# A change to a kernel

A Trainium2 kernel in raw Bass. Each change is traced through the code before it is run; then its result is given, and at the end why.

## The inputs

From the reference program:

~~~python
D_MODEL = 1024
BATCH = 1
SEQ = 512
DEPTH = 1
POOL_WINDOWS = (2, 4, 8, 16)
POOL_GROUPS = 4
POOL_GROUP_DIM = 128
POOL_WIDTH = POOL_GROUPS * POOL_GROUP_DIM
ATTN_HEADS = 8
ATTN_HEAD_DIM = 128
ATTN_WIDTH = ATTN_HEADS * ATTN_HEAD_DIM
KV_DIM = ATTN_HEAD_DIM
IDX_HEADS = 4
IDX_DIM = 64
TOPK_MAX = 256
Q_BLOCK = 128
N_BUCKETS = 32
MAX_DISTANCE = 128
N_MEM = 256
MEM_HEADS = 4
MEM_HEAD_DIM = 128
MEM_WIDTH = MEM_HEADS * MEM_HEAD_DIM
D_FF = -(-8 * D_MODEL // (3 * 256)) * 256
EPS = 1e-6
IN_SPLITS = (POOL_WIDTH, ATTN_WIDTH, KV_DIM, KV_DIM, IDX_HEADS * IDX_DIM, IDX_DIM, IDX_HEADS, D_MODEL, D_MODEL)
IN_WIDTH = sum(IN_SPLITS)
DEPTH_2 = 2
HEAD_DIM = 64
ATTN_WIDTH_2 = D_MODEL
N_Q_HEADS = ATTN_WIDTH_2 // HEAD_DIM
N_KV_HEADS = N_Q_HEADS // 4
Q_PER_KV = N_Q_HEADS // N_KV_HEADS
KV_WIDTH = N_KV_HEADS * HEAD_DIM
WINDOW = 128
ATTN_BLOCK = 128
D_INNER = D_MODEL
SSM_HEAD_DIM = 64
N_SSM_HEADS = D_INNER // SSM_HEAD_DIM
N_SSM_GROUPS = 2
D_STATE = 128
def setup_inputs(seed=0):
    out = dict(first_inputs(seed))
    for name, value in second_inputs(seed + 1).items():
        if name != "x":
            out[name + "_2"] = value
    return out
def setup_inputs(seed=0):
    import zlib
    import numpy as np
    out = dict(_drawn_inputs(seed))
    spreads = {}
    factors = {'norm_mix_post': 3.158,
     'pool_scale': 2.955,
     'norm_mem_pre': 3.69,
     'norm_mem_post': 3.562,
     'norm_ffn_pre': 3.335,
     'norm_ffn_post': 4.828,
     'conv_b_2': 7.653,
     'd_skip_2': 3.964,
     'ssm_norm_w_2': 24.552,
     'sinks_2': 4.912}
    for name, (base, spread) in spreads.items():
        noise = np.random.default_rng([zlib.crc32(name.encode()), seed]).standard_normal(out[name].shape)
        drawn = base * np.exp(spread * noise) if base else spread * noise
        out[name] = __import__('jax').numpy.asarray(drawn.astype(out[name].dtype))
    for name, factor in factors.items():
        out[name] = (out[name] * factor).astype(out[name].dtype)
    return out
~~~

## The kernel

This version passes the check below. Parts that the changes do not touch are left out, as marked.

~~~python
from contextlib import ExitStack
import numpy as np
import concourse.bass as bass
from concourse import mybir
F32 = mybir.dt.float32
F32R = mybir.dt.float32r
I32 = mybir.dt.int32
ALU = mybir.AluOpType
ACT = mybir.ActivationFunctionType
AX = mybir.AxisListType.X
P = 128
T = 512
NT = T // P
D = 1024
KD = D // P
BLOCKS = 8
RING = 4
# ... lines 18 to 28 left out
C_ID, C_ONE, C_CAUS, C_TRIL, C_DIST, C_HOT, C_INV, C_SLOPE = 0, 128, 256, 384, 512, 896, 1280, 1344
# ... lines 30 to 33 left out
L_CW, L_CB, L_SKIP, L_NORM, L_LNG, L_LNB, L_SINK, L_DTB, L_ALOG, L_N = 0, 48, 60, 68, 76, 84, 92, 108, 109, 110
class Signal:
    def __init__(self, sem, step=1):
        self.sem, self.step, self.n, self.at = sem, step, 0, {}
    def add(self, *key):
        self.n += self.step
        assert self.at.setdefault(key, self.n) == self.n, key
        return self.sem, self.step
    def __call__(self, *key):
        return self.sem, self.at.get(key, 1)
class Counting:
    def nothing(self, *a, **k):
        return self
    matmul = transpose = activation = tensor_tensor = tensor_scalar = scalar_tensor_tensor = nothing
# ... lines 48 to 54 stand in the diff
    "unit_hi", "unit_split",
    "unit_read", "tile", "total", "spread", "turned", "scores", "values", "rows", "chunk",
    "hi", "squared", "rstd", "copied", "relu", "rowed", "exped", "tanhed", "conv_begun",
    "lo", "summed", "scaled", "step", "indexed", "chosen", "masked", "evened", "moved", "gated", "updated",
    "convolved", "decay", "chunked",
)
class Memory:
    def __init__(self, nc, ctx, ins, out):
        base = (nc.sbuf_base + 63) // 64 * 64
        def at(name, kb, shape, dt=F32):
            size = 4 * int(np.prod(shape[1:]))
            assert base + kb * KB + size <= nc.sbuf_top, (name, kb, size)
            return nc.alloc_sbuf_tensor_at(name, shape, dt, offset=base + int(kb * KB))
        self.ins, self.out = ins, out
        self.bank, self.unit = {}, {}
# ... lines 70 to 76 left out
        self.SQ = at("SQ", 96, [P, 2, T])
        self.RSTD = at("RSTD", 100, [P, 2, T])
        self.CON = at("CON", 104, [P, C_N])
        self.PAR = at("PAR", 109.375, [P, Q_N])
        self.LPARS = at("LPARS", 109.75, [P, 2, L_N])
        self.LP = at("LP", 110.6875, [P, L_N])
        self.ST = at("ST", 111.125, [P, 64])
        self.ONES = at("ONES", 111.375, [P, 8])
        Z = 111.5
        self.IDENT = self.CON[:, C_ID:C_ID + P]
        self.ONEC = self.CON[:, C_ONE:C_ONE + 1]
        self.psum = [ctx.enter_context(nc.psum_tensor(f"bank{b}", [P, T], F32)) for b in range(8)]
# ... lines 89 to 121 left out
        self.kW = at("kW", Z + 0, [P, 2, T])
        self.vW = at("vW", Z + 4, [P, NT, 256])
        self.ATT = at("ATT", Z + 8, [P, KD, T])
        self.XS = at("XS", Z + 24, [P, KD, T])
        self.OH = at("OH", 64, [P, 2 * KD, T], F32R)
        self.OL = at("OL", Z + 8, [P, 2 * KD, T], F32R)
        self.bF = at("bF", Z + 40, [P, 2, T])
        self.cF = at("cF", Z + 44, [P, 2, T])
        self.dtF = at("dtF", Z + 48, [P, T])
        self.acF = at("acF", Z + 50, [P, T])
        self.TM = at("TM", Z + 52, [P, 6, 64])
        self.PV = at("PV", Z + 53.5, [P, D])
# ... lines 134 to 150 stand in the diff
        self.DTW = at("DTW", Z + 72, [P, 4, T])
        self.SINKB = at("SINKB", 111.4375, [P, 16])
MASK_AT = [256, 0, 384, 768]
TURN_AT = [0, 512, 1024, 896]
WIN_AT = [768, 0, 256, 512]
ATT_SCALE = 128.0 ** -0.5
def by_head(t):
    return t.rearrange("p (h d) -> p h d", d=64)
def over(t, n, w):
    return t.unsqueeze(2).to_broadcast([P, n, w])
def sync_program(e, m, s, n_units):
    for u in range(n_units):
        if u >= RING:
            e.wait_ge(*s["unit_split"](u - RING))
# ... lines 165 to 170 stand in the diff
    place = {"block": 0, "tile": 0}
    A_hi, A_lo = (lambda k: m.AH[:, k, :]), (lambda k: m.AL[:, k, :])
    def free(b):
        if b in emptied:
            e.wait_ge(*emptied[b])
    def product(o, hi, lo, nk, key, ks=None, cols=P, more=False, need=None, parts="hl"):
# ... lines 177 to 195 left out
    def next_bank():
        place["tile"] += 1
        return place["tile"] % 2
    def dense(hi, lo, nk, key, reader, n=T, **how):
# ... lines 200 to 202 left out
        emptied[b] = s[reader](*key)
    def group(hi, lo, nk, keys, reader, stage, between=None, before=None):
        m.bank.update((key, 2 + i) for i, key in enumerate(keys))
        for k in range(nk):
            if before:
                before(k)
            e.wait_ge(*s["hi"](*stage, k))
# ... lines 210 to 222 left out
    def mm(o, l, r, start, stop):
        return e.matmul(o, l, r, start=start, stop=stop, skip_group_check=True)
    def turn(o, a):
        k = a.shape[0]
        return e.transpose(o, a, m.IDENT[0:k, 0:k])
# ... lines 228 to 236 left out
        emptied[7] = s["step"](key, "v")
    def spread(key, slot, c=None, nt=NT):
# ... lines 239 to 244 left out
        emptied[6] = s["updated"]("x", key, KD - 1) if key in ("out", "memout", "down") else s["rstd"](key)
# ... lines 246 to 254 left out
    emptied[2] = s["indexed"]("w")
# ... lines 256 to 261 left out
    emptied[5] = s["copied"]("v")
    def index_scores(q):
# ... lines 264 to 266 left out
        for h in range(4):
            half, b = slice(64 * (h % 2), 64 * (h % 2) + 64), 2 + h % 2
# ... lines 269 to 324 left out
        for kb in range(NT):
# ... lines 326 to 328 left out
        emptied[b] = s["lo"]("att", h)
# ... lines 330 to 413 left out
        emptied[6] = s["lo"]("mematt", h)
# ... lines 415 to 445 left out
    for j in range(KD):
        dense(lambda k: m.DH[:, k, :], lambda k: m.DL[:, k, :], KF, ("down", j), "copied",
              need=lambda k: e.wait_ge(*s["lo"]("d", k)))
    total("down")
    spread("down", 1)
    for L in range(2):
# ... lines 452 to 457 left out
        e.wait_ge(*s["decay"](L))
# ... lines 459 to 465 left out
        w.then_inc(*s["turned"].add("dt", L))
        emptied[2] = s["moved"]("dt", L)
        for j in range(2):
            dense(A_hi, A_lo, KD, ("vw", L, j), "copied")
            e.wait_ge(*s["copied"]("vw", L, j))
            free(3 + j)
            for q in range(NT):
                w = turn(psum[3 + j][:, q * P:(q + 1) * P], m.vWF[:, j, q * P:(q + 1) * P])
# ... lines 474 to 521 stand in the diff
                free(b)
            product(psum[b][:, :], A_hi, A_lo, KD, ("za", L, c, t), ks=range(4 * part, 4 * part + 4), more=part == 0)
# ... lines 524 to 603 stand in the diff
                spread(("ssm", L, 0), 1)
        banks = [next_bank(), next_bank()]
        m.bank.update({("z", L, 0): banks[0], ("z", L, 1): banks[1]})
        O_hi, O_lo = (lambda k: m.OH[:, k, :]), (lambda k: m.OL[:, k, :])
        def two_tiles(ks):
            for k in ks:
                at = place["block"]
# ... lines 611 to 629 left out
        mm(psum[6][:, :], m.CON[:, C_ONE:C_ONE + P], m.X[:, KD - 1, :], False, True).then_inc(*s["total"].add("mean", L))
        emptied[6] = s["rstd"]("mean", L)
# ... lines 632 to 635 left out
def scalar_program(e, m, s, n_units):
    fed = [0]
    def feed(last):
        for u in range(fed[0], min(last + 1, n_units)):
            e.wait_ge(*s[f"raw{u % RING}"](u))
            if u >= RING:
                e.wait_ge(*s["unit_read"](u - RING))
            e.activation(m.WH[:, u % RING, :], m.RAW[:, u % RING, :], ACT.Copy).then_inc(*s["unit_hi"].add(u))
        fed[0] = max(fed[0], last + 1)
    def bank(*key):
        return m.psum[m.bank[key]][:, :]
    def copy(o, src, signal, *key, scale=1.0):
        e.activation(o, src, ACT.Copy, scale=scale).then_inc(*s[signal].add(*key))
# ... lines 649 to 658 left out
        e.activation(o, src, ACT.Tanh, scale=scale).then_inc(*s["tanhed"].add(*key))
# ... lines 660 to 791 left out
    def mem_exponents(h):
# ... lines 793 to 796 left out
        for q in range(NT):
            b = 2 + 2 * t + q // 2
            e.activation(m.PM[:, t, q * NM:(q + 1) * NM], m.psum[b][:, (q % 2) * NM:(q % 2 + 1) * NM], ACT.Exp,
                         scale=ATT_SCALE, bias=m.ST[:, 4 * t + q:4 * t + q + 1],
# ... lines 801 to 853 left out
    for L in range(2):
        def begin(j):
            e.wait_ge(*s["tile"]("xbc", L, j))
            if j > 1:
                e.wait_ge(*s["step"]("conv", L, j - 2))
            e.activation(m.ACV[:, j % 2, :], bank("xbc", L, j), ACT.Identity,
                         scale=m.LP[:, L_CW + 4 * j + 3:L_CW + 4 * j + 4],
                         bias=m.LP[:, L_CB + j:L_CB + j + 1]).then_inc(*s["conv_begun"].add(L, j))
# ... lines 862 to 867 left out
        for j in range(1, 12):
# ... lines 869 to 879 left out
            if j == 6:
                e.activation(m.ST[0:16, 56:57], m.LP[0:16, L_ALOG:L_ALOG + 1], ACT.Exp).then_inc(
                    *s["exped"].add("a", L))
                e.wait_ge(*s["step"]("abs", L))
                e.activation(m.DTW[0:16, 1, :], m.DTW[0:16, 1, :], ACT.Exp, scale=-1.0).then_inc(
                    *s["exped"].add("dt", L))
            if j == 7:
                e.wait_ge(*s["step"]("one more", L))
                e.activation(m.dtF[0:16, :], m.DTW[0:16, 2, :], ACT.Ln).then_inc(*s["exped"].add("log", L))
        conv_gate(11)
# ... lines 890 to 908 stand in the diff
            feed(m.unit["qw", L, c, t] + 3)
# ... lines 910 to 918 stand in the diff
                e.activation(pw, pw, ACT.Exp, scale=0.125, bias=m.ST[:, z + q:z + q + 1],
# ... lines 920 to 959 stand in the diff
                e.wait_ge(*s["step"]("gain", L, k - KD))
            copy(m.OH[:, k, :], src, "hi", "layerout", L, k)
        for j in range(KD):
# ... lines 963 to 965 left out
            if j == KD - 1:
                out_hi(0)
# ... lines 968 to 973 stand in the diff
            if j == 4:
                e.wait_ge(*s["total"](("ssm", L, 0)))
            square(("ssm", L, j // 4), j % 4, m.XS[:, j, :])
# ... lines 977 to 991 left out
        for k in range(KD):
# ... lines 993 to 996 left out
            else:
                e.dma_start(m.out[:, k, :], m.X[:, k, :]).then_inc(*s["stored"].add(k))
    e.wait_ge(*s["stored"](KD - 1))
def vector_program(e, m, s, n_units):
    ST = m.ST
    fed = [0]
    def feed(last):
        for u in range(fed[0], min(last + 1, n_units)):
            j = u % RING
            e.wait_ge(*s["unit_hi"](u))
            e.tensor_tensor(m.WL[:, j, :], m.RAW[:, j, :], m.WH[:, j, :].bitcast(F32), ALU.subtract).then_inc(
                *s["unit_split"].add(u))
        fed[0] = max(fed[0], last + 1)
# ... lines 1010 to 1013 left out
    def bank(*key):
        return m.psum[m.bank[key]][:, :]
    def stt(o, a, c, b, op0, op1):
        return e.scalar_tensor_tensor(out=o, in0=a, scalar=c, in1=b, op0=op0, op1=op1)
    def step(*key):
        return s["step"].add(*key)
    def after(*key):
        e.wait_ge(*s["step"](*key))
    def low(o, src, hi, *key, scale=1.0):
        e.wait_ge(*s["hi"](*key))
        stt(o, src, scale, hi.bitcast(F32), ALU.mult, ALU.subtract).then_inc(*s["lo"].add(*key))
# ... lines 1025 to 1030 left out
    def inverse_root(key, slot, eps, scale=1.0 / D, nt=NT, c=None):
# ... lines 1032 to 1043 left out
        e.tensor_scalar(u, t, 0.375, 1.25, ALU.mult, ALU.add).then_inc(*step(key, "slope"))
# ... lines 1045 to 1130 left out
    for g, win in enumerate(POOL_WINDOWS):
# ... lines 1132 to 1148 left out
    for g in range(4):
        low(m.BL[:, 4 + g, :], bank("mixed", g), m.BH[:, 4 + g, :], "mixed", g,
            scale=m.PAR[:, Q_PSCALE + g:Q_PSCALE + g + 1])
# ... lines 1152 to 1187 left out
    def normalise(h):
        t = h % 2
        den = ST[:, 8 + 4 * t:12 + 4 * t]
# ... lines 1191 to 1262 left out
    def mem_logits(h):
        t = h % 2
        mx = ST[:, 4 * t:4 * t + 4]
# ... lines 1266 to 1271 left out
    def mem_normalise(h):
        t = h % 2
        den = ST[:, 8 + 4 * t:12 + 4 * t]
# ... lines 1275 to 1321 left out
    def up(j):
        hg = m.HG[:, j % 2, :]
        e.wait_ge(*s["tanhed"]("gate", j))
        stt(hg, m.SQ[:, j % 2, :], 1.0, hg, ALU.add, ALU.mult).then_inc(*step("swish", j))
# ... lines 1326 to 1346 left out
    e.wait_ge(*s["spread"]("down"))
    for k in range(KD):
        update("down", m.YF, Q_FFNPOST, k)
# ... lines 1350 to 1356 stand in the diff
        after("lp copied", L)
        e.tensor_scalar(LP[:, L_CW:L_CW + 60], LP[:, L_CW:L_CW + 60], 0.5, None, ALU.mult, ALU.bypass).then_inc(
            *step("taps", L))
        e.tensor_copy(m.SINKB[:, :], LP[:, L_SINK:L_SINK + 16]).then_inc(*step("sinks", L))
# ... lines 1361 to 1367 stand in the diff
            for tap in (2, 1, 0):
                d = 3 - tap
                c = L_CW + 4 * j + tap
                i = stt(acc[:, d:T], o[:, 0:T - d], LP[:, c:c + 1], acc[:, d:T], ALU.mult, ALU.add)
# ... lines 1372 to 1376 left out
        def conv_out(j):
            dst = m.XS[:, j, :] if j < 8 else (m.bF[:, j - 8, :] if j < 10 else m.cF[:, j - 10, :])
            e.wait_ge(*s["tanhed"]("conv", L, j))
            stt(dst, m.TCV[:, j % 2, :], 1.0, m.ACV[:, j % 2, :], ALU.add, ALU.mult).then_inc(*step("conv", L, j))
        v, e1, u, t1 = (m.DTW[0:16, i, :] for i in range(4))
        dt, a16 = m.dtF[0:16, :], ST[0:16, 56:57]
        def decay_steps(n):
            if n == 0:
                stt(e1, v, -1.0, v, ALU.mult, ALU.max).then_inc(*step("abs", L))
                e.wait_ge(*s["exped"]("a", L))
                e.tensor_scalar(a16, a16, -1.0, None, ALU.mult, ALU.bypass).then_inc(*step("a", L))
            elif n == 1:
                e.wait_ge(*s["exped"]("dt", L))
                e.tensor_scalar(u, e1, 1.0, None, ALU.add, ALU.bypass).then_inc(*step("one more", L))
            elif n == 2:
                after("one more", L)
                e.tensor_scalar(t1, u, -1.0, None, ALU.add, ALU.bypass).then_inc(*step("rounded", L))
                after("rounded", L)
                e.tensor_tensor(e1, e1, t1, ALU.subtract).then_inc(*step("rest", L))
                e.wait_ge(*s["exped"]("log", L))
                e.reciprocal(u, u).then_inc(*step("inverse", L))
                after("inverse", L)
                e.tensor_tensor(e1, e1, u, ALU.mult).then_inc(*step("corrected", L))
            elif n == 3:
# ... lines 1401 to 1403 left out
                stt(dt, v, 0.0, e1, ALU.max, ALU.add).then_inc(*step("softplus", L))
                after("softplus", L)
                e.tensor_scalar(v, dt, a16, None, ALU.mult, ALU.bypass).then_inc(*step("rate", L))
            elif n == 4:
                after("rate", L)
                e.wait_ge(*s["ones"]())
                for c in range(NT):
                    ck = slice(c * P, (c + 1) * P)
                    i = e.tensor_tensor_scan(m.acF[0:16, ck], m.ONES[0:16, 0:1].to_broadcast([16, P]), v[:, ck], 0.0,
                                             ALU.mult, ALU.add)
                i.then_inc(*s["decay"].add(L))
# ... lines 1415 to 1418 left out
        e.tensor_scalar(v, bank("dt", L)[0:16, :], LP[0:16, L_DTB:L_DTB + 1], None, ALU.add, ALU.bypass).then_inc(
            *s["scaled"].add("dt", L))
        e.wait_ge(*s["scaled"]("dt", L))
        for j in range(1, 12):
# ... lines 1423 to 1426 left out
            elif 4 <= j < 11:
# ... lines 1428 to 1431 left out
        e.wait_ge(*s["turned"]("dt", L))
        e.tensor_copy(m.TM[:, 0:3, :], m.psum[2][:, 0:192].rearrange("p (a b) -> p a b", a=3)).then_inc(
# ... lines 1434 to 1440 stand in the diff
                *s["moved"].add("vw", L, j))
            feed(m.unit["vw", L, j] + 3)
# ... lines 1443 to 1556 stand in the diff
                out_lo(1)
            y = m.XS[:, j, :]
            e.wait_ge(*s["tanhed"]("zs", L, j))
            stt(m.TCV[:, j % 2, :], m.ACV[:, j % 2, :], 1.0, bank("zs", L, j), ALU.add, ALU.mult).then_inc(
                *s["gated"].add("zs", L, j))
            e.wait_ge(*s["gated"]("zs", L, j))
            stt(y, y, 0.5, m.TCV[:, j % 2, :], ALU.mult, ALU.mult).then_inc(*step("ssm y", L, j))
# ... lines 1564 to 1584 left out
        for j in range(KD):
# ... lines 1586 to 1590 left out
            stt(m.X[:, j, :], m.X[:, j, :], ALPHA, bank("z", L, j), ALU.mult, ALU.add).then_inc(*s["updated"].add("z", L, j))
# ... lines 1592 to 1639 left out
HEADS = [h for pair in PAIRS for h in pair]
def _stream(w):
    s = []
    win = w["w_in"]
# ... lines 1644 to 1649 left out
    add = lambda t: s.extend(_units(flat(t)))
# ... lines 1651 to 1679 left out
    for L in range(2):
        wi, wo = w["w_in_2"][L], w["w_out_2"][L]
        c = np.cumsum([0, 1024, 256, 256, 1024, 1024, 1536, 16])
        q, k, v, za, zs, xbc, dt = (wi[:, c[j]:c[j + 1]] for j in range(7))
# ... lines 1684 to 1702 left out
def _constants():
# ... lines 1704 to 1721 left out
    for g, win in enumerate(POOL_WINDOWS):
        con[:, C_INV + 16 * g:C_INV + 16 * g + 16] = 1.0 / np.minimum(np.arange(1, 17), win)
    slope = np.exp2(-8.0 * (np.array(HEADS) + 1) / 16)
# ... lines 1725 to 1735 left out
    for L in range(2):
# ... lines 1737 to 1746 left out
def kernel(**inputs):
# ... lines 1748 to 1752 left out
    arrays = {"ws": _stream(w), "x": feature_major(w["x"]), "mem": feature_major(w["mem"]), "con": _constants(),
              "par": par, "lpar": lpar}
# ... lines 1755 to 1760 stand in the diff
    y = np.asarray(r.results[0]["out_dram"])
    return np.ascontiguousarray(y.transpose(1, 0, 2).reshape(D, T).T)[None]
~~~

## The check

Each version is built for the chip and then run in the instruction-level simulator with its race detector on. The run must end, and the outputs must be finite and agree with the reference within bounds. A version can fail by a data race, a semaphore race, a deadlock, NaN or inf, wrong values, a read of memory that it has not written, or a refusal by the build. The simulator fills memory that was never written with NaN and refuses most reads of bytes that still belong to an earlier tile.

## Change 1, to the kernel above

~~~diff
--- before.py
+++ after.py
@@ -48,7 +48,7 @@
     tensor_copy = tensor_reduce = tensor_tensor_scan = reciprocal = max = match_replace = memset = nothing
     dma_start = wait_ge = then_inc = nothing
 DMA_SIGNALS = ("par", "con", "lpar", "mem", "strip", "row0", "row1", *(f"x{k}" for k in range(KD)),
-               *(f"raw{j}" for j in range(RING)), "stored")
+               *(f"raw{j}" for j in range(RING)), "rates", "rates_spread", "stored")
 SIGNALS = (
     *DMA_SIGNALS,
     "ones",
@@ -134,17 +134,13 @@
         self.qW = at("qW", Z + 57.5, [P, 2, T])
         self.PW = [at(f"PW{s}", Z + 61.5 + 3.5 * s, [P, 896]) for s in range(2)]
         self.PWT = [at(f"PWT{s}", Z + (68.5, 91)[s], [P, 896]) for s in range(2)]
-        self.ACH = at("ACH", 100, [16, T], F32R)
-        self.ACL = at("ACL", 102, [16, T], F32R)
-        self.ONEHOT = at("ONEHOT", 109.3125, [16, 16], F32R)
+        self.A = at("A", 100, [P, 8, P])
         self.XDD = at("XDD", Z + 48, [P, T])
         self.MX = at("MX", Z + 72, [P, 8, P])
         self.XDT = at("XDT", Z + 76, [P, D])
         self.CEX = at("CEX", Z + 80, [P, 8, P])
-        self.xC = at("xC", Z + 84, [P, KD, P])
-        self.bC = at("bC", Z + 88, [P, 2, P])
         self.CBT = at("CBT", Z + 89, [P, 2, P])
-        self.bT = at("bT", Z + 90, [P, 2, P])
+        self.bT = at("bT", Z + 84, [P, 2, 2, P])
         self.ACV = at("ACV", Z + 57.5, [P, 2, T])
         self.TCV = at("TCV", Z + 61.5, [P, 2, T])
         self.vWF = at("vWF", Z + 65.5, [P, 2, T])
@@ -165,6 +161,16 @@
         e.dma_start(m.RAW[:, u % RING, :], m.ins["ws"][u]).then_inc(*s[f"raw{u % RING}"].add(u))
 def gpsimd_program(e, m, s):
     e.memset(m.ONES[:, :], 1.0).then_inc(*s["ones"].add())
+    for L in range(2):
+        e.wait_ge(*s["decay"](L))
+        e.dma_start(m.ins["decays"][L], m.acF[0:16, :]).then_inc(*s["rates"].add(L))
+        e.wait_ge(*s["rates"](L))
+        for c in range(NT):
+            for g in range(2):
+                if c or g:
+                    e.wait_ge(*s["exped"]("decays", L, c if g else c - 1, 1 - g))
+                e.dma_start(m.A[:, :, :], m.ins["decays"][L, 8 * g:8 * g + 8, c * P:(c + 1) * P].partition_broadcast(P)).then_inc(
+                    *s["rates_spread"].add(L, c, g))
 def tensor_program(e, m, s):
     psum = m.psum
     emptied = {}
@@ -474,48 +480,61 @@
             w.then_inc(*s["turned"].add("vw", L, j))
             emptied[3 + j] = s["moved"]("vw", L, j)
         e.wait_ge(*s["moved"]("vw", L, 1))
-        e.wait_ge(*s["lo"]("decay", L))
         def win_query(c, t):
             dense(A_hi, A_lo, KD, ("qw", L, c, t), "copied")
-        def win_logits(c, t, hh):
-            half = slice(64 * hh, 64 * hh + 64)
+        def win_logits(c, t):
             e.wait_ge(*s["copied"]("qw", L, c, t))
             for q in (1, 2, 3, 0):
-                b, c0, n = 2 + WIN_AT[q] // T, WIN_AT[q] % T, 256 if q else P
-                if c0 == 0:
-                    free(b)
-                w = mm(psum[b][:, c0:c0 + n], m.qW[half, t, q * P:(q + 1) * P],
-                       m.kW[half, t, (q + 1) * P - n:(q + 1) * P], c0 == 0, True)
-                if q in (2, 0):
-                    w.then_inc(*s["scores"].add("win", L, c, t, hh, b))
-            for b in (2, 3):
-                emptied[b] = s["masked"]("win", L, c, t, hh, b)
-        def win_turn(c, t, hh):
-            pw = [m.PW[hh][:, WIN_AT[q]:WIN_AT[q] + (256 if q else P)] for q in range(NT)]
-            e.wait_ge(*s["evened"]("win", L, c, t, hh))
-            for kb in range(NT):
-                b, c0 = 2 + kb // 2, (kb % 2) * 256
-                if c0 == 0:
-                    free(b)
-                w = turn(psum[b][:, c0:c0 + P], pw[kb][:, 128:256] if kb else pw[0])
-                if kb < 3:
-                    w = turn(psum[b][:, c0 + P:c0 + 256], pw[kb + 1][:, 0:P])
-                if kb % 2:
-                    w.then_inc(*s["turned"].add("win", L, c, t, hh, b))
-                    emptied[b] = s["copied"]("pwt", L, c, t, hh, b)
-        def win_values(c, t, hh):
-            half = slice(64 * hh, 64 * hh + 64)
-            val = lambda b: m.vW[:, b, t * P + 64 * hh:t * P + 64 * hh + 64]
-            e.wait_ge(*s["copied"]("pwt", L, c, t, hh, 3))
-            if hh == 0:
-                free(4)
+                for hh in range(2):
+                    half = slice(64 * hh, 64 * hh + 64)
+                    b, c0, n = 2 + 2 * hh + WIN_AT[q] // T, WIN_AT[q] % T, 256 if q else P
+                    if c0 == 0:
+                        free(b)
+                    w = mm(psum[b][:, c0:c0 + n], m.qW[half, t, q * P:(q + 1) * P],
+                           m.kW[half, t, (q + 1) * P - n:(q + 1) * P], c0 == 0, True)
+                    if q in (2, 0):
+                        w.then_inc(*s["scores"].add("win", L, c, t, hh, b))
+            for hh in range(2):
+                for b in (2 + 2 * hh, 3 + 2 * hh):
+                    emptied[b] = s["masked"]("win", L, c, t, hh, b)
+        def win_turn(c, t):
+            for hh in range(2):
+                pw = [m.PW[hh][:, WIN_AT[q]:WIN_AT[q] + (256 if q else P)] for q in range(NT)]
+                e.wait_ge(*s["exped"]("win", L, c, t, hh))
+                for kb in range(NT):
+                    b, c0 = 2 + 2 * hh + kb // 2, (kb % 2) * 256
+                    if c0 == 0:
+                        free(b)
+                    w = turn(psum[b][:, c0:c0 + P], pw[kb][:, 128:256] if kb else pw[0])
+                    if kb < 3:
+                        w = turn(psum[b][:, c0 + P:c0 + 256], pw[kb + 1][:, 0:P])
+                    if kb % 2:
+                        w.then_inc(*s["turned"].add("win", L, c, t, hh, b))
+                        emptied[b] = s["copied"]("pwt", L, c, t, hh, b)
+        def win_spread(c, t):
+            b = m.bank["win", L, c, t] = next_bank()
+            e.wait_ge(*s["step"]("winweight", L, c, t))
+            free(b)
             for q in range(NT):
-                o = psum[4][half, q * P:(q + 1) * P]
-                w = mm(o, val(q), m.PWT[hh][:, q * 256:q * 256 + P], q == 0, q == 0)
-                if q:
-                    w = mm(o, val(q - 1), m.PWT[hh][:, (q - 1) * 256 + P:q * 256], False, True)
-            w.then_inc(*s["values"].add("win", L, c, t, hh))
-            emptied[4] = s["gated"]("win", L, c, t)
+                for hh in range(2):
+                    z = 12 * (2 * t + hh) + 4 + q
+                    w = mm(psum[b][64 * hh:64 * hh + 64, q * P:(q + 1) * P], m.ST[:, z:z + 1].to_broadcast([P, 64]),
+                           m.IDENT, q == 0, True)
+            w.then_inc(*s["spread"].add("win", L, c, t))
+            emptied[b] = s["evened"]("win", L, c, t)
+        def win_values(c, t):
+            e.wait_ge(*s["copied"]("pwt", L, c, t, 0, 3))
+            e.wait_ge(*s["copied"]("pwt", L, c, t, 1, 5))
+            free(6)
+            for q in range(NT):
+                for back in range(2 if q else 1):
+                    for hh in range(2):
+                        at = (q - 1) * 256 + P if back else q * 256
+                        w = mm(psum[6][64 * hh:64 * hh + 64, q * P:(q + 1) * P],
+                               m.vW[:, q - back, t * P + 64 * hh:t * P + 64 * hh + 64], m.PWT[hh][:, at:at + P],
+                               q == 0, back == 1 or q == 0)
+            w.then_inc(*s["values"].add("win", L, c, t))
+            emptied[6] = s["gated"]("win", L, c, t)
         def gate_half(c, t, part, b):
             if part == 0:
                 m.bank["za", L, c, t] = b
@@ -524,80 +543,75 @@
             emptied[b] = s["gated"]("za", L, c, t)
         def chunk_begin(c):
             ck = slice(c * P, (c + 1) * P)
-            e.wait_ge(*s["copied"]("xc", L, c))
-            free(7)
+            b = m.bank["cb", L, c] = next_bank()
+            free(b)
             for g in range(2):
-                mm(psum[7][:, g * P:(g + 1) * P], m.bC[:, g, :], m.cF[:, g, ck], g == 0, True)
+                mm(psum[b][:, g * P:(g + 1) * P], m.bF[:, g, ck], m.cF[:, g, ck], g == 0, True)
             for g in range(2):
-                w = turn(psum[7][:, (2 + g) * P:(3 + g) * P], m.bC[:, g, :])
+                w = turn(psum[b][:, (2 + g) * P:(3 + g) * P], m.bF[:, g, ck])
             w.then_inc(*s["chunk"].add("cb", L, c))
-            emptied[7] = s["copied"]("bt", L, c)
-            for g in range(2):
-                free(5 + g)
-                for j in range(4):
-                    w = turn(psum[5 + g][:, j * P:(j + 1) * P], m.xC[:, g * 4 + j, :])
-                w.then_inc(*s["chunk"].add("x", L, c, g))
-                emptied[5 + g] = s["chunked"]("xdt", L, c, g)
-        def chunk_decays(c, g):
-            ck = slice(c * P, (c + 1) * P)
-            for h4 in range(2):
-                b = 5 + h4
-                free(b)
-                for h in range(4):
-                    hd = g * 8 + h4 * 4 + h
-                    pick = m.ONEHOT[:, hd:hd + 1].to_broadcast([16, P])
-                    mm(psum[b][:, h * P:(h + 1) * P], pick, m.ACH[:, ck], h == 0, False)
-                    w = mm(psum[b][:, h * P:(h + 1) * P], pick, m.ACL[:, ck], False, True)
-                w.then_inc(*s["chunk"].add("a", L, c, g, h4))
-                emptied[b] = s["exped"]("cex", L, c, g, h4)
+            emptied[b] = s["copied"]("bt", L, c)
+        def chunk_x(c, g):
+            b = m.bank["x", L, c, g] = next_bank()
+            free(b)
+            for j in range(4):
+                w = turn(psum[b][:, j * P:(j + 1) * P], m.XS[:, g * 4 + j, c * P:(c + 1) * P])
+            w.then_inc(*s["chunk"].add("x", L, c, g))
+            emptied[b] = s["chunked"]("xdt", L, c, g)
         def chunk_state(c, g):
+            if c == NT - 1:
+                return
             e.wait_ge(*s["chunked"]("xdd", L, c, g))
             e.wait_ge(*s["copied"]("bt", L, c))
-            free(5)
-            mm(psum[5][:, :], m.bT[:, g, :], m.XDD[:, :], True, True).then_inc(*s["chunk"].add("state", L, c, g))
-            emptied[5] = s["chunked"]("pv", L, c, g)
+            free(7)
+            mm(psum[7][:, :], m.bT[:, c % 2, g, :], m.XDD[:, :], True, True).then_inc(*s["chunk"].add("state", L, c, g))
+            emptied[7] = s["chunked"]("pv", L, c, g)
         def chunk_out(c, g):
             e.wait_ge(*s["chunked"]("mx", L, c, g))
-            if c or g:
-                e.wait_ge(*s["chunked"]("pv", L, c if g else c - 1, 1 - g))
             free(7)
             for h in range(8):
                 hd = g * 8 + h
                 o = psum[7][64 * (h % 2):64 * (h % 2) + 64, (h // 2) * P:(h // 2 + 1) * P]
-                mm(o, m.PV[:, hd * 64:(hd + 1) * 64], m.CEX[:, h, :], h < 2, False)
-                w = mm(o, m.XDT[:, hd * 64:(hd + 1) * 64], m.MX[:, h, :], False, True)
+                if c:
+                    mm(o, m.PV[:, hd * 64:(hd + 1) * 64], m.CEX[:, h, :], h < 2, False)
+                w = mm(o, m.XDT[:, hd * 64:(hd + 1) * 64], m.MX[:, h, :], h < 2 and c == 0, True)
             w.then_inc(*s["chunk"].add("y", L, c, g))
             emptied[7] = s["chunked"]("y", L, c, g)
+        def pair_end(c):
+            win_spread(c, 1)
+            win_values(c, 1)
+            chunk_out(c, 1)
         for c in range(NT):
             win_query(c, 0)
+            if c:
+                pair_end(c - 1)
+            else:
+                e.wait_ge(*s["step"]("conv", L, 11))
             chunk_begin(c)
-            win_logits(c, 0, 0)
+            chunk_x(c, 0)
+            win_logits(c, 0)
+            chunk_x(c, 1)
             win_query(c, 1)
-            win_logits(c, 0, 1)
-            chunk_decays(c, 0)
+            if c:
+                chunk_state(c - 1, 1)
             zb = next_bank()
             gate_half(c, 0, 0, zb)
-            win_turn(c, 0, 0)
-            chunk_state(c, 0)
+            win_turn(c, 0)
             gate_half(c, 0, 1, zb)
-            win_values(c, 0, 0)
-            win_turn(c, 0, 1)
-            win_logits(c, 1, 0)
+            win_logits(c, 1)
+            win_values(c, 0)
             chunk_out(c, 0)
-            win_values(c, 0, 1)
-            win_logits(c, 1, 1)
-            chunk_decays(c, 1)
             zb = next_bank()
             gate_half(c, 1, 0, zb)
-            win_turn(c, 1, 0)
-            chunk_state(c, 1)
+            win_spread(c, 0)
+            place["tile"] += 1
+            chunk_state(c, 0)
             gate_half(c, 1, 1, zb)
-            win_values(c, 1, 0)
-            win_turn(c, 1, 1)
-            chunk_out(c, 1)
-            win_values(c, 1, 1)
+            win_turn(c, 1)
         for j in range(KD):
             dense(A_hi, A_lo, KD, ("zs", L, j), "gated")
+            if j == 0:
+                pair_end(NT - 1)
             if j == 4:
                 total(("ssm", L, 0), n=4)
             if j == 6:
@@ -890,19 +904,10 @@
         e.wait_ge(*s["step"]("end", L))
         e.activation(m.TM[:, 3, :], m.TM[:, 3, :], ACT.Exp).then_inc(*s["exped"].add("end", L))
         e.activation(m.TM[:, 4, :], m.TM[:, 2, :], ACT.Exp).then_inc(*s["exped"].add("carry", L))
-        copy(m.ACH[:, :], m.acF[0:16, :], "hi", "decay", L)
         for j in range(2):
             e.wait_ge(*s["tile"]("vw", L, j))
             copy(m.vWF[:, j, :], bank("vw", L, j), "copied", "vw", L, j)
             feed(m.unit["vw", L, j] + 3)
-        def chunk_copies(c):
-            ck = slice(c * P, (c + 1) * P)
-            if c == 0:
-                e.wait_ge(*s["step"]("conv", L, 11))
-            else:
-                e.wait_ge(*s["chunked"]("y", L, c - 1, 1))
-            copy(m.bC[:, :, :], m.bF[:, :, ck], "copied", "bc", L, c)
-            copy(m.xC[:, :, :], m.XS[:, :, ck], "copied", "xc", L, c)
         def win_query(c, t):
             e.wait_ge(*s["tile"]("qw", L, c, t))
             copy(m.qW[:, t, :], bank("qw", L, c, t), "copied", "qw", L, c, t)
@@ -910,9 +915,9 @@
         def b_turned(c):
             e.wait_ge(*s["chunk"]("cb", L, c))
             e.wait_ge(*s["chunked"]("cbt", L, c))
-            copy(m.bT[:, :, :].rearrange("p a b -> p (a b)"), m.psum[7][:, 256:512], "copied", "bt", L, c)
+            copy(m.bT[:, c % 2, :, :].rearrange("p a b -> p (a b)"), bank("cb", L, c)[:, 256:512], "copied", "bt", L, c)
         def win_exponents(c, t, hh):
-            z, hc = 12 * hh, (c * 2 + t) * 2 + hh
+            z, hc = 12 * (2 * t + hh), (c * 2 + t) * 2 + hh
             e.wait_ge(*s["step"]("winmax", L, c, t, hh))
             for q in range(NT):
                 pw = m.PW[hh][:, WIN_AT[q]:WIN_AT[q] + (256 if q else P)]
@@ -920,40 +925,43 @@
                              accum_out=m.ST[:, z + 4 + q:z + 5 + q])
             e.activation(m.ST[:, z + 8:z + 12], m.ST[:, z:z + 4], ACT.Exp, bias=m.SINKB[:, hc:hc + 1]).then_inc(
                 *s["exped"].add("win", L, c, t, hh))
-        def win_probs_out(c, t, hh):
-            for b, c0, n in ((2, 0, 512), (3, 512, 384)):
-                e.wait_ge(*s["turned"]("win", L, c, t, hh, b))
-                copy(m.PWT[hh][:, c0:c0 + n], m.psum[b][:, 0:n], "copied", "pwt", L, c, t, hh, b)
+        def win_probs_out(c, t):
+            for hh in range(2):
+                for b, c0, n in ((2 + 2 * hh, 0, 512), (3 + 2 * hh, 512, 384)):
+                    e.wait_ge(*s["turned"]("win", L, c, t, hh, b))
+                    copy(m.PWT[hh][:, c0:c0 + n], m.psum[b][:, 0:n], "copied", "pwt", L, c, t, hh, b)
         def chunk_exponents(c, g):
-            for h4 in range(2):
-                e.wait_ge(*s["step"]("decays", L, c, g, h4))
-                e.activation(m.CEX[:, 4 * h4:4 * h4 + 4, :], m.psum[5 + h4][:, :].rearrange("p (h l) -> p h l", h=4),
-                             ACT.Exp).then_inc(*s["exped"].add("cex", L, c, g, h4))
-            e.wait_ge(*s["step"]("capped", L, c, g))
-            e.activation(m.MX[:, :, :], m.MX[:, :, :], ACT.Exp).then_inc(*s["exped"].add("mx", L, c, g))
+            at = c * 16 + g * 8
+            if c or g:
+                e.wait_ge(*s["chunk"]("y", L, c if g else c - 1, 1 - g))
+            e.wait_ge(*s["rates_spread"](L, c, g))
+            for h in range(8):
+                i = e.activation(m.MX[:, h, :], m.A[:, h, :], ACT.Exp, bias=m.TM[:, 5, at + h:at + h + 1])
+            if c:
+                i = e.activation(m.CEX[:, :, :], m.A[:, :, :], ACT.Exp)
+            i.then_inc(*s["exped"].add("decays", L, c, g))
         def win_gate(c, t):
             e.wait_ge(*s["tile"]("za", L, c, t))
             if c or t:
                 e.wait_ge(*s["gated"]("za", L, c if t else c - 1, 1 - t))
             tanh(m.SQ[:, 0, :], bank("za", L, c, t), "za", L, c, t)
             feed(m.unit["za", L, c, t] + 3)
+        e.wait_ge(*s["step"]("conv", L, 11))
+        e.wait_ge(*s["step"]("less", L))
         for c in range(NT):
-            chunk_copies(c)
             win_query(c, 0)
             b_turned(c)
+            chunk_exponents(c, 0)
             win_exponents(c, 0, 0)
+            win_exponents(c, 0, 1)
             win_query(c, 1)
-            win_exponents(c, 0, 1)
-            chunk_exponents(c, 0)
-            win_probs_out(c, 0, 0)
+            win_probs_out(c, 0)
             win_gate(c, 0)
-            win_probs_out(c, 0, 1)
             win_exponents(c, 1, 0)
             win_exponents(c, 1, 1)
             chunk_exponents(c, 1)
-            win_probs_out(c, 1, 0)
             win_gate(c, 1)
-            win_probs_out(c, 1, 1)
+            win_probs_out(c, 1)
         def out_hi(k):
             src = m.ATT[:, k, :] if k < KD else m.XS[:, k - KD, :]
             if k >= KD:
@@ -968,6 +976,8 @@
                 out_hi(1)
             if j > 1:
                 e.wait_ge(*s["step"]("ssm y", L, j - 2))
+            elif j == 0:
+                e.wait_ge(*s["chunk"]("y", L, NT - 1, 0))
             tanh(m.ACV[:, j % 2, :], bank("zs", L, j), "zs", L, j)
             feed(m.unit["zs", L, j] + 3)
             e.wait_ge(*s["step"]("ssm y", L, j))
@@ -1350,7 +1360,6 @@
         low(m.AL[:, k, :], m.X[:, k, :], m.AH[:, k, :], "layer", 0, k)
         feed_group(m.unit["down", KD - 1] + 1, k)
     e.wait_ge(*s["lpar"]())
-    e.tensor_copy(m.ONEHOT[:, :], m.IDENT[0:16, 0:16]).then_inc(*step("onehot"))
     for L in range(2):
         LP = m.LP
         e.tensor_copy(LP[:, :], m.LPARS[:, L, :]).then_inc(*step("lp copied", L))
@@ -1361,7 +1370,6 @@
         after("sinks", L)
         e.tensor_scalar(LP[:, L_SINK:L_SINK + 16], LP[:, L_SINK:L_SINK + 16], -8.0, None, ALU.mult, ALU.bypass).then_inc(
             *step("lp", L))
-        e.memset(m.PV[:, :], 0.0).then_inc(*step("state", L))
         def taps(j):
             acc, o = m.ACV[:, j % 2, :], bank("xbc", L, j)
             e.wait_ge(*s["conv_begun"](L, j))
@@ -1434,7 +1442,7 @@
             *s["moved"].add("dt", L))
         e.wait_ge(*s["moved"]("dt", L))
         e.tensor_tensor(m.TM[:, 3, :], m.TM[:, 2, :], m.TM[:, 1, :], ALU.subtract).then_inc(*step("end", L))
-        low(m.ACL[:, :], m.acF[0:16, :], m.ACH[:, :], "decay", L)
+        e.tensor_scalar(m.TM[:, 5, :], m.TM[:, 1, :], -1.0, None, ALU.mult, ALU.bypass).then_inc(*step("less", L))
         for j in range(2):
             e.wait_ge(*s["turned"]("vw", L, j))
             e.tensor_copy(m.vW[:, :, j * P:(j + 1) * P], m.psum[3 + j][:, :].rearrange("p (a b) -> p a b", a=NT)).then_inc(
@@ -1443,114 +1451,132 @@
         e.wait_ge(*s["exped"]("carry", L))
         def chunk_begin(c):
             e.wait_ge(*s["chunk"]("cb", L, c))
-            e.tensor_tensor(m.CBT[:, :, :], m.psum[7][:, 0:256].rearrange("p (g l) -> p g l", g=2),
+            e.tensor_tensor(m.CBT[:, :, :], bank("cb", L, c)[:, 0:256].rearrange("p (g l) -> p g l", g=2),
                             m.CON[:, C_TRIL:C_TRIL + P].unsqueeze(1).to_broadcast([P, 2, P]), ALU.mult).then_inc(
                 *s["chunked"].add("cbt", L, c))
-            for g in range(2):
-                e.wait_ge(*s["chunk"]("x", L, c, g))
-                e.tensor_tensor(by_head(m.XDT[:, g * T:(g + 1) * T]), by_head(m.psum[5 + g][:, :]),
-                                over(m.TM[:, 0, c * 16 + g * 8:c * 16 + g * 8 + 8], 8, 64), ALU.mult).then_inc(
-                    *s["chunked"].add("xdt", L, c, g))
+        def chunk_x(c, g):
+            e.wait_ge(*s["chunk"]("x", L, c, g))
+            e.tensor_tensor(by_head(m.XDT[:, g * T:(g + 1) * T]), by_head(bank("x", L, c, g)),
+                            over(m.TM[:, 0, c * 16 + g * 8:c * 16 + g * 8 + 8], 8, 64), ALU.mult).then_inc(
+                *s["chunked"].add("xdt", L, c, g))
         def win_logits(c, t, hh):
-            z, hc = 12 * hh, (c * 2 + t) * 2 + hh
+            z, hc, b = 12 * (2 * t + hh), (c * 2 + t) * 2 + hh, 2 + 2 * hh
             PW, slope, mx = m.PW[hh], m.CON[:, C_SLOPE + hc:C_SLOPE + hc + 1], ST[:, z:z + 4]
-            e.wait_ge(*s["scores"]("win", L, c, t, hh, 2))
+            e.wait_ge(*s["scores"]("win", L, c, t, hh, b))
             stt(PW[:, 0:512].rearrange("p (a b) -> p a b", a=2),
                 m.CON[:, C_DIST:C_DIST + 256].unsqueeze(1).to_broadcast([P, 2, 256]), slope,
-                m.psum[2][:, :].rearrange("p (a b) -> p a b", a=2), ALU.mult, ALU.add).then_inc(
-                *s["masked"].add("win", L, c, t, hh, 2))
-            e.wait_ge(*s["scores"]("win", L, c, t, hh, 3))
-            stt(PW[:, 512:896], m.CON[:, C_DIST:C_DIST + 384], slope, m.psum[3][:, 0:384], ALU.mult, ALU.add).then_inc(
-                *s["masked"].add("win", L, c, t, hh, 3))
-            e.wait_ge(*s["masked"]("win", L, c, t, hh, 3))
+                m.psum[b][:, :].rearrange("p (a b) -> p a b", a=2), ALU.mult, ALU.add).then_inc(
+                *s["masked"].add("win", L, c, t, hh, b))
+            e.wait_ge(*s["scores"]("win", L, c, t, hh, b + 1))
+            stt(PW[:, 512:896], m.CON[:, C_DIST:C_DIST + 384], slope, m.psum[b + 1][:, 0:384], ALU.mult, ALU.add).then_inc(
+                *s["masked"].add("win", L, c, t, hh, b + 1))
+            e.wait_ge(*s["masked"]("win", L, c, t, hh, b + 1))
             e.tensor_reduce(mx[:, 1:4], PW[:, 0:768].rearrange("p (a b) -> p a b", a=3), AX, ALU.max, negate=True)
             e.tensor_reduce(mx[:, 0:1], PW[:, 768:896], AX, ALU.max, negate=True).then_inc(*step("winmaxes", L, c, t, hh))
             after("winmaxes", L, c, t, hh)
             e.tensor_scalar(mx, mx, LP[:, L_SINK + hc:L_SINK + hc + 1], 0.125, ALU.min, ALU.mult).then_inc(
                 *step("winmax", L, c, t, hh))
-        def win_normalise(c, t, hh):
-            z = 12 * hh
-            den = ST[:, z + 4:z + 8]
-            e.wait_ge(*s["exped"]("win", L, c, t, hh))
-            e.tensor_tensor(den, den, ST[:, z + 8:z + 12], ALU.add).then_inc(*step("windens", L, c, t, hh))
-            after("windens", L, c, t, hh)
-            e.reciprocal(den, den).then_inc(*step("winweight", L, c, t, hh))
-            after("winweight", L, c, t, hh)
-            for q in range(NT):
-                pw = m.PW[hh][:, WIN_AT[q]:WIN_AT[q] + (256 if q else P)]
-                i = e.tensor_scalar(pw, pw, den[:, q:q + 1], None, ALU.mult, ALU.bypass)
-            i.then_inc(*s["evened"].add("win", L, c, t, hh))
+        def win_weights(c, t):
+            pair = ST[:, 24 * t:24 * t + 24].rearrange("p (h a) -> p h a", h=2)
+            den = pair[:, :, 4:8]
+            e.wait_ge(*s["exped"]("win", L, c, t, 1))
+            e.tensor_tensor(den, den, pair[:, :, 8:12], ALU.add).then_inc(*step("windens", L, c, t))
+            after("windens", L, c, t)
+            e.reciprocal(den, den).then_inc(*step("winweight", L, c, t))
         def chunk_decays(c, g):
             at = c * 16 + g * 8
-            e.wait_ge(*s["chunked"]("xdt", L, c, 1))
-            e.tensor_tensor(by_head(m.XDD[:, :]), by_head(m.XDT[:, g * T:(g + 1) * T]), over(m.TM[:, 3, at:at + 8], 8, 64),
-                            ALU.mult).then_inc(*s["chunked"].add("xdd", L, c, g))
-            for h4 in range(2):
-                e.wait_ge(*s["chunk"]("a", L, c, g, h4))
-                e.tensor_tensor(m.MX[:, 4 * h4:4 * h4 + 4, :], m.psum[5 + h4][:, :].rearrange("p (h l) -> p h l", h=4),
-                                over(m.TM[:, 1, at + 4 * h4:at + 4 * h4 + 4], 4, P), ALU.subtract).then_inc(
-                    *step("decays", L, c, g, h4))
-            after("decays", L, c, g, 1)
-            e.tensor_scalar(m.MX[:, :, :], m.MX[:, :, :], 0.0, None, ALU.min, ALU.bypass).then_inc(*step("capped", L, c, g))
-            e.wait_ge(*s["exped"]("cex", L, c, g, 1))
-            e.tensor_tensor(m.CEX[:, :, :], m.CEX[:, :, :],
-                            m.cF[:, g:g + 1, c * P:(c + 1) * P].to_broadcast([P, 8, P]), ALU.mult).then_inc(
-                *step("c decayed", L, c, g))
-            e.wait_ge(*s["exped"]("mx", L, c, g))
-            e.tensor_tensor(m.MX[:, :, :], m.MX[:, :, :], m.CBT[:, g:g + 1, :].to_broadcast([P, 8, P]), ALU.mult).then_inc(
-                *s["chunked"].add("mx", L, c, g))
+            e.wait_ge(*s["exped"]("decays", L, c, g))
+            e.wait_ge(*s["chunked"]("cbt", L, c))
+            i = stt(m.MX[:, :, :], m.MX[:, :, :], 1.0, m.CBT[:, g:g + 1, :].to_broadcast([P, 8, P]), ALU.min, ALU.mult)
+            if c:
+                i = e.tensor_tensor(m.CEX[:, :, :], m.CEX[:, :, :],
+                                    m.cF[:, g:g + 1, c * P:(c + 1) * P].to_broadcast([P, 8, P]), ALU.mult)
+            i.then_inc(*s["chunked"].add("mx", L, c, g))
+            if c < NT - 1:
+                e.wait_ge(*s["chunked"]("xdt", L, c, g))
+                if c or g:
+                    e.wait_ge(*s["chunk"]("state", L, c if g else c - 1, 1 - g))
+                e.tensor_tensor(by_head(m.XDD[:, :]), by_head(m.XDT[:, g * T:(g + 1) * T]),
+                                over(m.TM[:, 3, at:at + 8], 8, 64), ALU.mult).then_inc(*s["chunked"].add("xdd", L, c, g))
         def win_gate(c, t):
             e.wait_ge(*s["tanhed"]("za", L, c, t))
+            if c or t:
+                e.wait_ge(*s["gated"]("win", L, c if t else c - 1, 1 - t))
             stt(m.SQ[:, 1, :], m.SQ[:, 0, :], 1.0, bank("za", L, c, t), ALU.add, ALU.mult).then_inc(
                 *s["gated"].add("za", L, c, t))
+        def win_even(c, t):
+            e.wait_ge(*s["spread"]("win", L, c, t))
+            e.wait_ge(*s["gated"]("za", L, c, t))
+            e.tensor_tensor(m.SQ[:, 1, :], m.SQ[:, 1, :], bank("win", L, c, t), ALU.mult).then_inc(
+                *s["evened"].add("win", L, c, t))
+        def win_out(c, t):
+            e.wait_ge(*s["values"]("win", L, c, t))
+            e.wait_ge(*s["evened"]("win", L, c, t))
+            stt(m.ATT[:, c * 2 + t, :], m.psum[6][:, :], 0.5, m.SQ[:, 1, :], ALU.mult, ALU.mult).then_inc(
+                *s["gated"].add("win", L, c, t))
         def chunk_out(c, g):
-            at, ck = c * 16 + g * 8, slice(c * P, (c + 1) * P)
-            pv = m.PV[:, g * T:(g + 1) * T]
             e.wait_ge(*s["chunk"]("y", L, c, g))
-            e.tensor_tensor(by_head(pv), by_head(pv), over(m.TM[:, 4, at:at + 8], 8, 64), ALU.mult).then_inc(
-                *step("carried", L, c, g))
-            after("carried", L, c, g)
-            e.tensor_tensor(pv, pv, m.psum[5][:, :], ALU.add).then_inc(*s["chunked"].add("pv", L, c, g))
             for j in range(4):
-                k = g * 4 + j
-                i = stt(m.XS[:, k, ck], m.xC[:, k, :], LP[:, L_SKIP + k:L_SKIP + k + 1],
-                        m.psum[7][:, j * P:(j + 1) * P], ALU.mult, ALU.add)
+                x = m.XS[:, g * 4 + j, c * P:(c + 1) * P]
+                i = stt(x, x, LP[:, L_SKIP + g * 4 + j:L_SKIP + g * 4 + j + 1], m.psum[7][:, j * P:(j + 1) * P],
+                        ALU.mult, ALU.add)
             i.then_inc(*s["chunked"].add("y", L, c, g))
-        def win_out(c, t):
-            e.wait_ge(*s["values"]("win", L, c, t, 1))
-            e.wait_ge(*s["gated"]("za", L, c, t))
-            stt(m.ATT[:, c * 2 + t, :], m.psum[4][:, :], 0.5, m.SQ[:, 1, :], ALU.mult, ALU.mult).then_inc(
-                *s["gated"].add("win", L, c, t))
+        def chunk_state(c, g):
+            at, pv = c * 16 + g * 8, m.PV[:, g * T:(g + 1) * T]
+            if c == NT - 1:
+                return
+            if c:
+                e.tensor_tensor(by_head(pv), by_head(pv), over(m.TM[:, 4, at:at + 8], 8, 64), ALU.mult).then_inc(
+                    *step("carried", L, c, g))
+                after("carried", L, c, g)
+                e.wait_ge(*s["chunk"]("state", L, c, g))
+                e.tensor_tensor(pv, pv, m.psum[7][:, :], ALU.add).then_inc(*s["chunked"].add("pv", L, c, g))
+            else:
+                e.wait_ge(*s["chunk"]("state", L, c, g))
+                e.tensor_copy(pv, m.psum[7][:, :]).then_inc(*s["chunked"].add("pv", L, c, g))
         for c in range(NT):
+            if c:
+                win_even(c - 1, 1)
             chunk_begin(c)
+            chunk_x(c, 0)
+            if c:
+                win_out(c - 1, 1)
             win_logits(c, 0, 0)
+            chunk_x(c, 1)
+            if c:
+                chunk_out(c - 1, 1)
+            win_logits(c, 0, 1)
+            if c:
+                chunk_state(c - 1, 1)
             feed(m.unit["qw", L, c, 0] + 3)
-            win_logits(c, 0, 1)
+            chunk_decays(c, 0)
+            win_weights(c, 0)
             feed(m.unit["qw", L, c, 1] + 3)
-            win_normalise(c, 0, 0)
-            chunk_decays(c, 0)
-            win_normalise(c, 0, 1)
             win_gate(c, 0)
             win_logits(c, 1, 0)
+            chunk_out(c, 0)
+            win_logits(c, 1, 1)
             feed(m.unit["za", L, c, 0] + 3)
-            chunk_out(c, 0)
+            win_even(c, 0)
             win_out(c, 0)
-            win_logits(c, 1, 1)
-            win_normalise(c, 1, 0)
+            chunk_state(c, 0)
+            win_weights(c, 1)
+            feed(m.unit["za", L, c, 1] + 3)
+            win_gate(c, 1)
             chunk_decays(c, 1)
-            win_normalise(c, 1, 1)
-            win_gate(c, 1)
-            feed(m.unit["za", L, c, 1] + 3)
-            chunk_out(c, 1)
-            win_out(c, 1)
         def gain(k, slot):
             y = m.XS[:, k, :]
             stt(y, y, LP[:, L_NORM + k:L_NORM + k + 1], m.RSTD[:, slot, :], ALU.mult, ALU.mult).then_inc(*step("gain", L, k))
         def out_lo(k):
             low(m.OL[:, k, :], m.ATT[:, k, :] if k < KD else m.XS[:, k - KD, :], m.OH[:, k, :], "layerout", L, k)
-        e.wait_ge(*s["chunked"]("y", L, NT - 1, 1))
+        e.wait_ge(*s["chunked"]("y", L, NT - 1, 0))
         for j in range(KD):
+            if j == 1:
+                win_even(NT - 1, 1)
+                win_out(NT - 1, 1)
+                chunk_out(NT - 1, 1)
             if j == 4:
+                e.wait_ge(*s["chunked"]("y", L, NT - 1, 1))
                 inverse_root(("ssm", L, 0), 1, EPS2, scale=1.0 / 512)
             if j == KD - 1:
                 out_lo(0)
@@ -1755,6 +1781,7 @@
     nc = bacc.Bacc("TRN2", target_bir_lowering=False, num_devices=1)
     ins = {n: nc.dram_tensor(f"{n}_dram", a.shape, F32, kind="ExternalInput").ap() for n, a in arrays.items()}
     ins["scratch"] = nc.dram_tensor("bias_rows", (8, P, 384), F32, kind="Internal").ap()
+    ins["decays"] = nc.dram_tensor("decay_rows", (2, 16, T), F32, kind="Internal").ap()
     out = nc.dram_tensor("out_dram", (P, KD, T), F32, kind="ExternalOutput").ap()
     build(nc, ins, out, arrays["ws"].shape[0])
     r = run_spmd(nc, [{f"{n}_dram": a for n, a in arrays.items()}], core_ids=[0])
~~~

### Trace

1. The hunks in order.
- DMA signals: adds `rates`, `rates_spread`.
- Memory: `ACH`, `ACL`, `ONEHOT`, `xC`, `bC` go; `A` at 100 KB (4 KiB); `bT` becomes two slots at Z+84.
- gpsimd: stores `acF` to DRAM, then 8 broadcast loads into `A` per layer.
- tensor, window: heads paired in banks 2..5, values in bank 6, `win_spread` in bank 0/1.
- tensor, chunks: `cb` and `x` in banks 0/1, state and y in bank 7, `pair_end` delayed one chunk.
- scalar: no chunk copies, exps read `A`, the wait on `conv 11` moved ahead of the loop, new waits on `less`, `y`.
- vector: `TM[:, 5]`, cap after exp, `win_weights`, `win_even`, in-place `XS`, `PV` copied at c=0.
- host: DRAM `decays` (2, 16, 512).

2. `A` covers 100..104 KB, the same bytes as `RSTD`. Could the first load hit a live `RSTD`? gpsimd waits `decay(L)`, which vector increments after `update("down")` at L=0, and at L=1 after xbc products that need every k of the normalised input. At the other end, slot 1 is rewritten for ssm at j==6, after vector waited `exped("decays", L, 3, 1)`, the last read of `A`. Ordered both ways.

3. The loads: (0,0) follows `wait_ge(rates(L))`, so the DRAM bytes have landed. (0,1) waits `exped("decays",0,0)`; (1,0) waits (0,1); (3,1) waits (3,0). Each exped came after scalar waited the matching `rates_spread`, so only one load is in flight and waits at 16, 32, ... 256 are each met by one DMA. That matters because, as the Trainium skill's DMA page says, two DMAs in flight on one semaphore can fill a count early. `acF` is rewritten at L=1 only after vector saw layer 0's expeds, hence after `rates(0)`. The shape `[8,128]` broadcast to 128 partitions matches `[P,8,P]`.

4. Overlays. `qW` (Z+57.5..61.5) lies on `ACV`; scalar waits `step conv 11` before the first query copy. `PW[0]` lies on `TCV`; vector writes it after waiting `chunk cb(0)`, which tensor issues after its wait on `step conv 11`. `MX` and `XDT` lie on `DTW` (Z+72..80); scalar waits `less`, which follows `moved dt`. `XDD` lies on `dtF`, already transposed. `bT` is 2 KiB, 84..86, below `CBT` at 89. At the end `ACV` returns: scalar at j==0 waits `chunk y(3,0)`, issued after the logits of (3,1). `TCV` slot 0 overwrites `PW[0]`, read by `win_turn(3,1)`; scalar's `probs_out(3,1)` waited `turned` before the tanh that vector waits for.

5. Banks 0/1 with c≥1, P the query's bank: query0 P, spread(c-1,1) Q, cb P, x0 Q, x1 P, query1 Q, za0 P, za1 Q, spread(c,0) P, then `place["tile"] += 1`, next query P. Frees: cb waits `copied qw`, x0 waits `evened(c-1,1)`, x1 waits `copied bt`, query1 waits `xdt(c,0)`, za0 waits `xdt(c,1)`, za1 waits `copied qw(c,1)`, spread waits `gated za(c,0)`, query waits `evened(c,0)`. Each names the last reader; the bt copy itself waits on `cbt`, so vector and scalar do not meet in that bank. At c=0 the parity shifts with the same pattern.

6. Bank 7: state(c-1,1) frees on y(c-1,1); y(c,0) on pv(c-1,1); state(c,0) on y(c,0); y(c,1) on pv(c,0). At c=3 states return on both engines, so y(3,1) frees on y(3,0). Bank 6 values free on `gated win`, and the later ssm spread follows that. Banks 2..5 alternate between `masked` and `copied pwt`.

7. Start flags. The PSUM page of the Trainium skill says a `first_mm` clears the bank over the written quadrants. `win_values`: q=0 starts once per 64-partition half; q=1 back=0 finds clear bits and overwrites, back=1 accumulates. `win_spread`: the same start pattern, out[m,n] = weight[n]. `chunk_out` at c=0: `h < 2 and c == 0` starts each half once; h=2..7 overwrite clear columns. At c=1 the `PV` product starts and the `XDT` one adds. Neither `PV` nor `CEX` is read at c=0, so the missing memset and exp leave no unwritten read.

8. Is the removed wait on `pv` in `chunk_out` replaced? Vector runs `chunk_state(c-1,1)` before `chunk_decays(c,0)`, and both count on `chunked`; waiting mx(c,0) implies pv(c-1,1). In reverse, PV scaling comes after vector waited y(c,g).

9. Other reuse. XDT half 1: `chunk_x(c,1)` writes before vector's `chunk_out(c-1,1)`. Is y(c-1,1) finished? It waits `chunk x(c,1)`, issued later on tensor, and the TensorE page of the Trainium skill has matmuls complete in program order. `bT` slot c%2 was last read by state(c-2,1), before cb(c). XDD waits the earlier `state`. ST columns 0..47 hold four groups; spread(c-1,1) precedes scores(c,1), so new accumulators are safe; a16 sits at 56. `SQ[:,1]` stays live until `win_out(3,1)` at j==1, ahead of `ssm y 1`, which scalar awaits before its second square; the body of `square` is left out.

10. Deadlock, c=1. Vector: even(0,1) needs spread(0,1), issued after query(1,0), whose bank needs evened(0,0), done. begin(1) needs cb(1). x(1,1) needs bt(1) by scalar, which comes before scalar's exponents. state(0,1) needs query(1,1). Are its weights fed, with the vector feed placed later? If each product is one unit, the previous feed `za(0,1)+3` reaches unit za(1,0), beyond qw(1,1). `feed(za(c,1)+3)` waits on scalar's gate(c,1), which needs the exponents of (c,1), y(c,0) and state(c,0), all released earlier. The tail: zs0, then pair_end(3), matches vector's j==0 then j==1. No cycle appears.

11. Numbers. `TM[:,5] = -TM[:,1]`, so `MX = exp(A - ac_s)`. For l<s the argument is positive and up to the sum of 127 rates. The old min at 0 came before the exp; now exp may reach inf. The following `min 1.0` gives 1, and times the zero of the masked `CBT` gives 0, so the stored result is finite. Whether an inf between the two trips the simulator depends on unseen rates and settings. Unnormalised probabilities times the spread 1/den equal the old normalised values.

12. Operands: `win_even`, `win_out` and `chunk_out` each read one PSUM tensor; the broadcast ST column is an SBUF stationary operand; gpsimd touches no PSUM. All are legal.

13. No ordering or indexing fault emerges. The riskiest access is `A` over `RSTD` by DMA, closed by `e.wait_ge(*s["decay"](L))` and the exped chain. The remaining risk is the exp overflow before the cap, possible but not shown to reach an output. The forecast is a pass.

Verdict before the run: it passes the check (chance of passing: 77 in 100).

### Result

The version produced NaN or inf.

~~~text
NonfiniteError: dt.float32@A_116_set:[[1024, 128], [1, 128]]_acted has 4119 nonfinite elements, 25.140380859375%
~~~

## Trying a fix

Step 11 found it: `exp(A - ac_s)` runs before the cap, so scalar's activation of one 128 by 128 slice of `A` (row pitch 1024) gives 4119 of 16384 nonfinite elements. The cap must precede Exp; Relu on the negated difference supplies that on the same engine.

~~~diff
--- before.py
+++ after.py
@@ -937,5 +937,8 @@
             e.wait_ge(*s["rates_spread"](L, c, g))
             for h in range(8):
-                i = e.activation(m.MX[:, h, :], m.A[:, h, :], ACT.Exp, bias=m.TM[:, 5, at + h:at + h + 1])
+                i = e.activation(m.MX[:, h, :], m.A[:, h, :], ACT.Relu, scale=-1.0, bias=m.TM[:, 1, at + h:at + h + 1])
+            i.then_inc(*s["exped"].add("shifted", L, c, g))
+            e.wait_ge(*s["exped"]("shifted", L, c, g))
+            i = e.activation(m.MX[:, :, :], m.MX[:, :, :], ACT.Exp, scale=-1.0)
             if c:
                 i = e.activation(m.CEX[:, :, :], m.A[:, :, :], ACT.Exp)
~~~

`max(ac_s - A, 0)` is finite and nonnegative, so the Exp with scale -1.0 never exceeds about 1, and causal entries keep their values. The new `exped` key orders the in-place Exp after all eight Relu writes; `less` already follows the write of `TM[:, 1]`. No space is added and no cycle arises. The remaining risk is a race or wrong value elsewhere in this large change that the early stop hid. Chance of passing: 82 in 100.

The patched version failed with a data race.

~~~text
RaceCondition: Single-core race (core 0)
WRITE(SUMS_55) without proper synchronization with prior op READ(PWT1_115) which is PE instruction #4844, but this WRITE is only synchronized with PE instructions through #4826.
Prior Instruction I-6074 :  PE Matmult out=[dt.float32@bank6_set+33024:[[512, 64], [1, 128]]] in=[dt.float32@PWT1_115_set+384:[[896, 128], [1, 128]], dt.float32@vW_100_set+448:[[1024, 128], [1, 64]]] start_tensor_calc=False stop_tensor_calc=True tile_size=(128, 64) tile_position=(0, 64) 
Current Instruction I-10610 : ACT Activation wait:S[s_step]>=398 out=[dt.float32@SUMS_55_set:[[512, 128], [1, 512]]] in=[dt.float32@XS_102_set:[[4096, 128], [1, 512]], 0, 1, 0] func=ActivationFunctionType.Square  update:S[s_squared]++1
~~~

### A second try, on top of the first

The first fault is gone; another that it hid now shows. The new message pairs a PE matmul reading `PWT1`, offset 384, against scalar's Square of `XS` into `SUMS`. `PWT1` +384, `vW` +448 and `bank6` +33024 fit `win_values(3, 1)` at q=2, back=1, hh=1. `SUMS` evidently shares bytes with `PWT[1]`; its placement is left out. Change 1 moved these values into `pair_end(NT - 1)`, behind the `zs` 0 tile. At j==0 scalar waits only for `ssm y` 0, which vector reaches without the last values, so the first square may overwrite probabilities still being read. A repair must make scalar wait for `values(3, 1)` before that square. The later squares follow it on the same engine, and the tanh and weight feed need not wait.

~~~diff
--- before.py
+++ after.py
@@ -985,4 +985,6 @@
             feed(m.unit["zs", L, j] + 3)
             e.wait_ge(*s["step"]("ssm y", L, j))
+            if j == 0:
+                e.wait_ge(*s["values"]("win", L, NT - 1, 1))
             if j == 4:
                 e.wait_ge(*s["total"](("ssm", L, 0)))
~~~

`values(3, 1)` is signalled on the last matmul of `win_values`, so every read of `PWT1` precedes the square. Tensor reaches it after `zs` 0 with only `winweight`, `copied pwt`, `gated za` and `gated win(3, 0)` needed, none behind this square, so no cycle forms. The left-out layout could still hide another overlay at the delayed tail, such as one reached by `chunk_out(3, 1)`. Chance of passing: 80 in 100.

The patched version passed the check.

The run passes with both patches in place; the patched version was not run on a chip. The new wait cures the race: the last values' signal now precedes the first square. The second try says that at j==0 scalar waits only for `ssm y` 0. Ahead of the tanh it also waits for `chunk y(3, 0)`, which tensor issues before the last values, so that wait does not cover them either. Nor is a wait on `values(3, 1)` itself the only repair: a wait on a signal that implies it, or issuing the last values before the `zs` 0 tile, would order them too. The first patch gives up the merge of shift and Exp, and the `CEX` Exp could sit between Relu and its wait. `ALU.min` with 1.0 and the values in `TM[:, 5]` are now unneeded. That `SUMS` shares bytes with `PWT[1]` rests on the race message, since its placement is left out.

## Why change 1 failed

The first rule is the check's own: in the simulator an activation's result may not be nonfinite, even where a later min removes it. It comes from the message. Before the change, `ALU.min` with 0.0 stood ahead of Exp, so the exponent was never positive.

On a chip, any huge or infinite value would become 1.0 under the late min, the same factor the original's cap gives, so only the checker objects to that fault. No chip run shows it.

The second rule: a write over shared bytes must be ordered after every read of the earlier contents, and a wait covers only what the waited signal implies. Before the change, tensor issued the last window values ahead of the `zs` tiles, so scalar's tanh on tile 0, which needs that tile, already implied them. With `pair_end(NT - 1)` behind tile 0, neither that tile nor `ssm y` 0 implies them. The signal on the last values matmul does.

The trace in hindsight. Step 11 found the place and left it open: "the stored result is finite. Whether an inf between the two trips the simulator depends on unseen rates and settings." The final product is finite, but the inf is stored before it: the activation writes `MX`, and vector reads it from there. Step 13 makes the slip: it treats the overflow as harmless unless it reaches an output, and forecasts a pass.

The size was never estimated. An average rate magnitude of about 0.70, which is 88.7 / 127, already overflows the farthest pair.

The second fault was missed. Step 4 follows `ACV` and `TCV` into the tail but not `PWT[1]`, and step 9 checks the squares against `SQ[:, 1]` alone and notes that the body of `square` is left out. Step 10 sets the delayed `pair_end(3)` against vector's order for deadlock; it does not ask what scalar may write meanwhile. Step 13 then says "No ordering or indexing fault emerges", which the second run contradicts.

To carry over. When a change moves a clamp from before an exponential to after it, bound the unclamped argument over the masked half as well, against about 88.7 in fp32. An inf that a later min removes still fails a check on every intermediate value. When a change delays a read past a signal, look again at every write that relied on that signal, overlays included.
